# Mamba gated norm: adding the two squared tiles of a group on the Vector engine before the ones-matmul

A Trainium2 kernel in raw Bass, reviewed for correctness before it was run.

## The reference

~~~python
import math
import jax
import jax.numpy as jnp
from jax import lax
import numpy as np
D_MODEL = 1024
BATCH = 1
SEQ = 256
DEPTH = 4
CHUNK = 64
N_MIXERS = 3
N_LAYERS_A = (DEPTH + 2) // 3
N_LAYERS_B = (DEPTH + 1) // 3
N_LAYERS_C = DEPTH // 3
RMS_EPS = 1e-6
N_MOD = 6
D_FF = -(-8 * D_MODEL // (3 * 256)) * 256
M_D_INNER = 2 * D_MODEL
M_HEAD_DIM = 64
M_HEADS = M_D_INNER // M_HEAD_DIM
M_GROUPS = 8
M_D_STATE = 128
M_D_CONV = 4
M_CONV_DIM = M_D_INNER + 2 * M_GROUPS * M_D_STATE
M_D_IN_PROJ = M_D_INNER + M_CONV_DIM + M_HEADS
R_HEAD_DIM = 64
R_HEADS = D_MODEL // R_HEAD_DIM
R_DECAY_LORA = max(32, int(round(1.8 * D_MODEL ** 0.5 / 32)) * 32)
R_AAA_LORA = max(32, int(round(1.8 * D_MODEL ** 0.5 / 32)) * 32)
R_GATE_LORA = max(32, int(round(0.6 * D_MODEL ** 0.8 / 32)) * 32)
R_GN_EPS = 64e-5
F_HEAD_DIM = 64
F_HEADS = D_MODEL // F_HEAD_DIM
Q_BLOCK = 128
kernel_name = 'hybrid_ssd_rwkv7_fox_adaln_trunk'
def rms_norm(x, w, eps=RMS_EPS):
    xf = x.astype(jnp.float32)
    y = xf * lax.rsqrt(jnp.mean(xf * xf, axis=-1, keepdims=True) + eps)
    return (y * w.astype(jnp.float32)).astype(x.dtype)
def causal_depthwise_conv(u, w, b):
    k = w.shape[0]
    out = lax.conv_general_dilated(
        u, w[:, None, :], window_strides=(1,), padding=[(k - 1, 0)],
        dimension_numbers=('NWC', 'WIO', 'NWC'), feature_group_count=u.shape[-1])
    return out + b
def segsum(a):
    t = a.shape[-1]
    a_rep = jnp.broadcast_to(a[..., None], a.shape + (t,))
    a_rep = jnp.where(jnp.tril(jnp.ones((t, t), bool), -1), a_rep, 0.0)
    ss = jnp.cumsum(a_rep, axis=-2)
    return jnp.where(jnp.tril(jnp.ones((t, t), bool)), ss, -jnp.inf)
def ssd_chunked(x, dt, A, Bm, Cm):
    b, s, h, p = x.shape
    g, n = Bm.shape[-2:]
    j = h // g
    nc = s // CHUNK
    xd = (x.astype(jnp.float32) * dt[..., None]).reshape(b, nc, CHUNK, g, j, p)
    a = (dt * A).reshape(b, nc, CHUNK, g, j).transpose(0, 3, 4, 1, 2)
    Bc = Bm.astype(jnp.float32).reshape(b, nc, CHUNK, g, n)
    Cc = Cm.astype(jnp.float32).reshape(b, nc, CHUNK, g, n)
    a_cs = jnp.cumsum(a, axis=-1)
    Lmat = jnp.exp(segsum(a))
    scores = jnp.einsum('bclgn,bcmgn->bgclm', Cc, Bc)
    y_diag = jnp.einsum('bgclm,bgjclm,bcmgjp->bclgjp', scores, Lmat, xd)
    decay_states = jnp.exp(a_cs[..., -1:] - a_cs)
    states = jnp.einsum('bclgn,bgjcl,bclgjp->bcgjpn', Bc, decay_states, xd)
    chunk_decay = jnp.exp(a_cs[..., -1])
    def step(carry, inp):
        st, dec = inp
        return carry * dec[..., None, None] + st, carry
    init = jnp.zeros((b, g, j, p, n), jnp.float32)
    _, prev = lax.scan(step, init, (jnp.moveaxis(states, 1, 0), jnp.moveaxis(chunk_decay, -1, 0)))
    prev = jnp.moveaxis(prev, 0, 1)
    y_off = jnp.einsum('bclgn,bcgjpn,bgjcl->bclgjp', Cc, prev, jnp.exp(a_cs))
    return (y_diag + y_off).reshape(b, s, h, p).astype(x.dtype)
def mamba2_mixer(h, in_w, conv_w, conv_b, dt_bias, A_log, d_skip, norm_w, out_w):
    b, s, _ = h.shape
    zxbcdt = h @ in_w
    z, xbc, dt = jnp.split(zxbcdt, [M_D_INNER, M_D_INNER + M_CONV_DIM], axis=-1)
    xbc = jax.nn.silu(causal_depthwise_conv(xbc, conv_w, conv_b))
    xs, Bm, Cm = jnp.split(xbc, [M_D_INNER, M_D_INNER + M_GROUPS * M_D_STATE], axis=-1)
    xs = xs.reshape(b, s, M_HEADS, M_HEAD_DIM)
    Bm = Bm.reshape(b, s, M_GROUPS, M_D_STATE)
    Cm = Cm.reshape(b, s, M_GROUPS, M_D_STATE)
    dt = jax.nn.softplus((dt + dt_bias).astype(jnp.float32))
    A = -jnp.exp(A_log.astype(jnp.float32))
    y = ssd_chunked(xs, dt, A, Bm, Cm) + xs * d_skip[:, None]
    yg = (y.reshape(b, s, M_D_INNER) * jax.nn.silu(z)).reshape(b, s, M_GROUPS, -1)
    yg = rms_norm(yg, norm_w.reshape(M_GROUPS, -1)).reshape(b, s, M_D_INNER)
    return yg @ out_w
def rwkv7_mixer(h, mix, w_rkv, w0, w1, w2, a0, a1, a2, g1, g2, k_k, k_a, r_k, lnx_w, lnx_b, out_w):
    b, s, d = h.shape
    f32 = jnp.float32
    dx = jnp.pad(h, ((0, 0), (1, 0), (0, 0)))[:, :-1] - h
    xs = h[None] + dx[None] * mix[:, None, None, :]
    r, k, v = jnp.einsum('nbsd,nde->nbse', xs[:3], w_rkv)
    w_log = -jax.nn.softplus(-(w0 + jnp.tanh(xs[3] @ w1) @ w2)) - 0.5
    decay = jnp.exp(-jnp.exp(w_log.astype(f32)))
    a = jax.nn.sigmoid(a0 + (xs[4] @ a1) @ a2)
    g = jax.nn.sigmoid(xs[5] @ g1) @ g2
    def heads(t):
        return t.reshape(b, s, R_HEADS, R_HEAD_DIM).astype(f32)
    kk = heads(k * k_k)
    kk = kk / jnp.maximum(jnp.linalg.norm(kk, axis=-1, keepdims=True), 1e-12)
    k = k * (1 + (a - 1) * k_a)
    rh, kh, vh, ah, wh = heads(r), heads(k), heads(v), heads(a), heads(decay)
    def step(state, inp):
        r_t, w_t, k_t, v_t, kk_t, bb_t = inp
        sa = jnp.einsum('bhij,bhj->bhi', state, -kk_t)
        state = (state * w_t[:, :, None, :] + sa[..., None] * bb_t[:, :, None, :]
                 + v_t[..., None] * k_t[:, :, None, :])
        return state, jnp.einsum('bhij,bhj->bhi', state, r_t)
    tm = lambda t: jnp.moveaxis(t, 1, 0)
    s0 = jnp.zeros((b, R_HEADS, R_HEAD_DIM, R_HEAD_DIM), f32)
    _, y = lax.scan(step, s0, (tm(rh), tm(wh), tm(kh), tm(vh), tm(kk), tm(kk * ah)))
    y = jnp.moveaxis(y, 0, 1)
    mu = jnp.mean(y, axis=-1, keepdims=True)
    var = jnp.mean(jnp.square(y - mu), axis=-1, keepdims=True)
    y = ((y - mu) * lax.rsqrt(var + R_GN_EPS)).reshape(b, s, d) * lnx_w + lnx_b
    bonus = jnp.sum(rh * kh * r_k, axis=-1, keepdims=True) * vh
    y = (y + bonus.reshape(b, s, d)).astype(h.dtype)
    return (y * g) @ out_w
def fox_mixer(h, qkvf_w, fgate_b, q_norm_w, k_norm_w, out_w):
    b, s, d = h.shape
    proj = h @ qkvf_w
    q, k, v, f = jnp.split(proj, [d, 2 * d, 3 * d], axis=-1)
    q = rms_norm(q.reshape(b, s, F_HEADS, F_HEAD_DIM), q_norm_w).transpose(0, 2, 1, 3)
    k = rms_norm(k.reshape(b, s, F_HEADS, F_HEAD_DIM), k_norm_w).transpose(0, 2, 1, 3)
    v = v.reshape(b, s, F_HEADS, F_HEAD_DIM).transpose(0, 2, 1, 3)
    log_f = jax.nn.log_sigmoid((f + fgate_b).astype(jnp.float32))
    cum = jnp.cumsum(log_f, axis=1).transpose(0, 2, 1)
    scale = F_HEAD_DIM ** -0.5
    outs = []
    for qb in range(s // Q_BLOCK):
        q0 = qb * Q_BLOCK
        kend = q0 + Q_BLOCK
        logits = jnp.einsum('bhqd,bhkd->bhqk', q[:, :, q0:kend], k[:, :, :kend]).astype(jnp.float32) * scale
        logits = logits + cum[:, :, q0:kend, None] - cum[:, :, None, :kend]
        mask = (q0 + jnp.arange(Q_BLOCK))[:, None] >= jnp.arange(kend)[None, :]
        p = jax.nn.softmax(jnp.where(mask, logits, -jnp.inf), axis=-1)
        outs.append(jnp.einsum('bhqk,bhkd->bhqd', p.astype(v.dtype), v[:, :, :kend]))
    o = jnp.concatenate(outs, axis=2).transpose(0, 2, 1, 3).reshape(b, s, d)
    return o @ out_w
def swiglu_ffn(h, w1, w3, w2):
    return (jax.nn.silu(h @ w1) * (h @ w3)) @ w2
def setup_inputs(seed: int = 0) -> dict:
    key = jax.random.key(seed)
    keys = jax.random.split(key, 48)
    counter = [0]
    f32 = jnp.float32
    def nk():
        counter[0] += 1
        return keys[counter[0] - 1]
    def nrm(shape, scale):
        return jax.random.normal(nk(), shape, f32) * scale
    def unif(shape, lo, hi):
        return jax.random.uniform(nk(), shape, f32, lo, hi)
    D = D_MODEL
    na, nb, nc = N_LAYERS_A, N_LAYERS_B, N_LAYERS_C
    inv = lambda n: n ** -0.5
    x = nrm((BATCH, SEQ, D), 1.0)
    c = nrm((BATCH, D), 1.0)
    ada_w = nrm((DEPTH, D, N_MOD * D), 0.1 * inv(D))
    ada_b = nrm((DEPTH, N_MOD * D), 0.02)
    norm1_w = 1.0 + nrm((DEPTH, D), 0.02)
    norm2_w = 1.0 + nrm((DEPTH, D), 0.02)
    ffn_w1 = nrm((DEPTH, D, D_FF), inv(D))
    ffn_w3 = nrm((DEPTH, D, D_FF), inv(D))
    ffn_w2 = nrm((DEPTH, D_FF, D), inv(D_FF))
    m_in_w = nrm((na, D, M_D_IN_PROJ), inv(D))
    m_conv_w = nrm((na, M_D_CONV, M_CONV_DIM), inv(M_D_CONV))
    m_conv_b = nrm((na, M_CONV_DIM), 0.02)
    dt0 = jnp.exp(unif((na, M_HEADS), math.log(1e-3), math.log(1e-1)))
    m_dt_bias = dt0 + jnp.log(-jnp.expm1(-dt0))
    m_A_log = jnp.log(unif((na, M_HEADS), 1.0, 16.0))
    m_D = 1.0 + nrm((na, M_HEADS), 0.1)
    m_norm_w = 1.0 + nrm((na, M_D_INNER), 0.02)
    m_out_w = nrm((na, M_D_INNER, D), inv(M_D_INNER))
    r_mix = unif((nb, 6, D), 0.0, 1.0)
    r_w_rkv = nrm((nb, 3, D, D), inv(D))
    r_w0 = unif((nb, D), -6.0, 1.0)
    r_w1 = nrm((nb, D, R_DECAY_LORA), inv(D))
    r_w2 = nrm((nb, R_DECAY_LORA, D), 0.5 * inv(R_DECAY_LORA))
    r_a0 = nrm((nb, D), 0.1)
    r_a1 = nrm((nb, D, R_AAA_LORA), inv(D))
    r_a2 = nrm((nb, R_AAA_LORA, D), 0.5 * inv(R_AAA_LORA))
    r_g1 = nrm((nb, D, R_GATE_LORA), inv(D))
    r_g2 = nrm((nb, R_GATE_LORA, D), inv(R_GATE_LORA))
    r_k_k = 0.85 + nrm((nb, D), 0.02)
    r_k_a = 1.0 + nrm((nb, D), 0.02)
    r_r_k = nrm((nb, R_HEADS, R_HEAD_DIM), 0.1)
    r_lnx_w = 1.0 + nrm((nb, D), 0.02)
    r_lnx_b = nrm((nb, D), 0.02)
    r_out_w = nrm((nb, D, D), inv(D))
    f_qkvf_w = nrm((nc, D, 3 * D + F_HEADS), inv(D))
    f_fgate_b = unif((nc, F_HEADS), 1.0, 5.0)
    f_q_norm_w = 1.0 + nrm((nc, F_HEAD_DIM), 0.02)
    f_k_norm_w = 1.0 + nrm((nc, F_HEAD_DIM), 0.02)
    f_out_w = nrm((nc, D, D), inv(D))
    return {
        'x': x, 'c': c, 'ada_w': ada_w, 'ada_b': ada_b,
        'norm1_w': norm1_w, 'norm2_w': norm2_w,
        'ffn_w1': ffn_w1, 'ffn_w3': ffn_w3, 'ffn_w2': ffn_w2,
        'm_in_w': m_in_w, 'm_conv_w': m_conv_w, 'm_conv_b': m_conv_b,
        'm_dt_bias': m_dt_bias, 'm_A_log': m_A_log, 'm_D': m_D,
        'm_norm_w': m_norm_w, 'm_out_w': m_out_w,
        'r_mix': r_mix, 'r_w_rkv': r_w_rkv, 'r_w0': r_w0, 'r_w1': r_w1, 'r_w2': r_w2,
        'r_a0': r_a0, 'r_a1': r_a1, 'r_a2': r_a2, 'r_g1': r_g1, 'r_g2': r_g2,
        'r_k_k': r_k_k, 'r_k_a': r_k_a, 'r_r_k': r_r_k,
        'r_lnx_w': r_lnx_w, 'r_lnx_b': r_lnx_b, 'r_out_w': r_out_w,
        'f_qkvf_w': f_qkvf_w, 'f_fgate_b': f_fgate_b,
        'f_q_norm_w': f_q_norm_w, 'f_k_norm_w': f_k_norm_w, 'f_out_w': f_out_w,
    }
def reference(x, c, ada_w, ada_b, norm1_w, norm2_w, ffn_w1, ffn_w3, ffn_w2,
              m_in_w, m_conv_w, m_conv_b, m_dt_bias, m_A_log, m_D, m_norm_w, m_out_w,
              r_mix, r_w_rkv, r_w0, r_w1, r_w2, r_a0, r_a1, r_a2, r_g1, r_g2,
              r_k_k, r_k_a, r_r_k, r_lnx_w, r_lnx_b, r_out_w,
              f_qkvf_w, f_fgate_b, f_q_norm_w, f_k_norm_w, f_out_w):
    cond = jax.nn.silu(c)
    ia = ib = ic = 0
    for i in range(DEPTH):
        mod = (cond @ ada_w[i] + ada_b[i])[:, None, :]
        sh1, sc1, gt1, sh2, sc2, gt2 = jnp.split(mod, N_MOD, axis=-1)
        h = rms_norm(x, norm1_w[i]) * (1 + sc1) + sh1
        kind = i % N_MIXERS
        if kind == 0:
            y = mamba2_mixer(h, m_in_w[ia], m_conv_w[ia], m_conv_b[ia], m_dt_bias[ia],
                             m_A_log[ia], m_D[ia], m_norm_w[ia], m_out_w[ia])
            ia += 1
        elif kind == 1:
            y = rwkv7_mixer(h, r_mix[ib], r_w_rkv[ib], r_w0[ib], r_w1[ib], r_w2[ib],
                            r_a0[ib], r_a1[ib], r_a2[ib], r_g1[ib], r_g2[ib],
                            r_k_k[ib], r_k_a[ib], r_r_k[ib], r_lnx_w[ib], r_lnx_b[ib], r_out_w[ib])
            ib += 1
        else:
            y = fox_mixer(h, f_qkvf_w[ic], f_fgate_b[ic], f_q_norm_w[ic], f_k_norm_w[ic], f_out_w[ic])
            ic += 1
        x = x + (1 + gt1) * y
        h = rms_norm(x, norm2_w[i]) * (1 + sc2) + sh2
        x = x + (1 + gt2) * swiglu_ffn(h, ffn_w1[i], ffn_w3[i], ffn_w2[i])
    return x
_drawn_inputs = setup_inputs
def setup_inputs(seed=0):
    import zlib
    import numpy as np
    out = dict(_drawn_inputs(seed))
    spreads = {}
    factors = {'r_w1': 4.009,
     'r_w2': 4.121,
     'r_a0': 2.889,
     'r_k_k': 8.0,
     'r_k_a': 4.964,
     'r_lnx_w': 6.085,
     'r_lnx_b': 5.798,
     'f_q_norm_w': 8.0,
     'f_k_norm_w': 8.0}
    for name, (base, spread) in spreads.items():
        noise = np.random.default_rng([zlib.crc32(name.encode()), seed]).standard_normal(out[name].shape)
        drawn = base * np.exp(spread * noise) if base else spread * noise
        out[name] = jnp.asarray(drawn.astype(out[name].dtype))
    for name, factor in factors.items():
        out[name] = (out[name] * factor).astype(out[name].dtype)
    return out
~~~

## The kernel before

This version passed the check below.

Parts that the change does not touch are left out, as marked.

~~~python
from contextlib import ExitStack
import math
import numpy as np
import concourse.bass as bass
from concourse import mybir
ALU = mybir.AluOpType
ACT = mybir.ActivationFunctionType
AX = mybir.AxisListType
F32 = mybir.dt.float32
F32R = mybir.dt.float32r
P = 128
D = 1024
S = 256
DEPTH = 4
KD = D // P
TT = S // P
NB = 512
DFF = 2816
KF = DFF // P
M_IN = 2048
M_KT = M_IN // P
M_XBC = 4096
M_G = 8
M_H = 32
HD = 64
R_H = 16
LORA = 64
LORA_G = 160
CH = 64
NC = S // CH
EPS = 1e-6
R_GN_EPS = 64e-5
E_HALF = math.exp(-0.5)
UNIT = 1024
SLOT = 2 * UNIT
RING = 4
UNITS = 5
NADA = 24
EARLY = 4
WOVEN = 4
REFILL = (5, 9, 13, 17, 21, 26)
BEFORE_SUMS = max(EARLY + 1, WOVEN + 2)
MIXER_REDUCED = {8: 2, 10: 3, 13: 4}
NEG = -1e30
VECTORS = [("c", KD), ("norm1_w", 4 * KD), ("norm2_w", 4 * KD), ("m_conv_w", 256), ("m_conv_b", 64),
           ("m_norm_w", 32), ("r_mix", 48), ("r_w0", 8), ("r_a0", 8), ("r_k_k", 8), ("r_k_a", 8),
           ("r_r_k", 8), ("r_lnx_w", 8), ("r_lnx_b", 8), ("ada_b", 192)]
COL = {}
# ... lines 49 to 52 left out
NVEC = _at
NVT = -(-NVEC // P)
N_ROWS = 1
VEC_LAYOUT = {"c": "a d -> (a d)", "ada_b": "a d -> (a d)", "norm1_w": "a d -> (a d)", "norm2_w": "a d -> (a d)", "m_conv_w": "a b d -> (a b d)",
# ... lines 57 to 69 left out
def trunk(nc, t, out):
    with ExitStack() as ctx:
        def sb(name, shape):
            return ctx.enter_context(nc.sbuf_tensor(name, shape, F32))
        def sem(name):
            return ctx.enter_context(nc.semaphore(name))
        base = -(-nc.sbuf_base // 32) * 32
        ARENA = 25600
# ... lines 78 to 89 left out
        ident = sb("ident", [P, P])
        ones = sb("ones", [P, P])
        halves = sb("halves", [P, P])
        upto = sb("upto", [P, 384])
# ... lines 94 to 96 left out
        ident_r = ctx.enter_context(nc.sbuf_tensor("ident_r", [P, P], F32R))
        neg_r = ctx.enter_context(nc.sbuf_tensor("neg_r", [P, P], F32R))
        sel_r = ctx.enter_context(nc.sbuf_tensor("sel_r", [P, M_H], F32R))
# ... lines 100 to 113 left out
        w_hi = ctx.enter_context(nc.sbuf_tensor("w_hi", [P, UNITS, UNIT], F32R))
        w_lo = ctx.enter_context(nc.sbuf_tensor("w_lo", [P, UNITS, UNIT], F32R))
        assert nc.sbuf_base == w_base + 4 * 2 * UNITS * UNIT
        wn_hi = ctx.enter_context(nc.sbuf_tensor("wn_hi", [P, KD, M_H], F32R))
        wn_lo = ctx.enter_context(nc.sbuf_tensor("wn_lo", [P, KD, M_H], F32R))
# ... lines 119 to 128 left out
        psum_acc = [ctx.enter_context(nc.psum_tensor(f"psum_acc{i}", [P, NB], F32)) for i in range(4)]
        psum_act = [ctx.enter_context(nc.psum_tensor(f"psum_act{i}", [P, NB], F32)) for i in range(2)]
        psum_dve = [ctx.enter_context(nc.psum_tensor(f"psum_dve{i}", [P, NB], F32)) for i in range(2)]
# ... lines 132 to 148 left out
        xd = carve(8192, TT, M_IN)
        sqz = carve(8192, M_KT, S)
        scT = carve(12288, M_G, 384)
        dec = carve(15744, 6, 384)
        def decay_place(h):
# ... lines 154 to 175 left out
        NE = 2 * R_H
# ... lines 177 to 183 left out
        r_key_query = arena[:, 6144:14336].rearrange("p (a x) -> p a x", a=2)
        r_T = {c: carve(24576 + 512 * (c - 1), KD, HD) for c in (1, 2)}
        r_St = {c: carve(6144 + 512 * (c - 1), KD, HD) for c in (1, 2, 3)}
        r_F1 = carve(7680, KD, HD)
        r_hid = carve(18432, 3, S)
        r_vt = hT[:, :, :].rearrange("p a b -> p (a b)").rearrange("p (t d) -> p t d", t=TT)
        r_bt = arena[:, 0:2048].rearrange("p (t d) -> p t d", t=TT)
        r_kt = arena[:, 4096:6144].rearrange("p (t d) -> p t d", t=TT)
        r_xsR, r_xsG = r_v, carve(21504, KD, S)
        r_raw, r_E = unsplit("r_raw", 4096, KD, S), unsplit("r_E", 6144, KD, S)
        r_gate = r_a
        r_hgS = sb("r_hgS", [P, 2, S])
        r_F2 = r_hgS[:, :, :].rearrange("p a (k d) -> p (a k) d", d=HD)
        part_rows = sb("part_rows", [P, S])
        act_full, act_free = sem("act_bank_full"), sem("act_bank_free")
        dve_full, dve_free = sem("dve_bank_full"), sem("dve_bank_free")
        aux_full, aux_free = sem("aux_bank_full"), sem("aux_bank_free")
        woven_full, woven_read = sem("woven_gates_full"), sem("woven_gates_read")
        acc_full, acc_free = sem("acc_full"), sem("acc_free")
        act_step, dve_step, pool_step = sem("act_step"), sem("dve_step"), sem("pool_step")
        landed = [sem(f"slot_landed{i}") for i in range(RING)]
        ada_used, unit_used = sem("ada_slot_used"), sem("unit_used")
        hi_ready, split_ready = sem("unit_hi_ready"), sem("unit_split_ready")
        h_hi_ready, h_split, g_hi_ready, g_split = sem("h_hi_ready"), sem("h_split"), sem("g_hi_ready"), sem("g_split")
        ident_ready = sem("identity_ready")
        wn_split = sem("narrow_weight_split")
        vcol_ready = sem("vectors_ready")
        consts, vec_landed, x_landed, row_landed = sem("consts"), sem("vectors_landed"), sem("x_landed"), sem("rows_landed")
        first_tap = sem("conv_first_tap")
        masks_ready, nbias_landed = sem("masks_ready"), sem("narrow_bias_landed")
        selectors_ready, pieces_ready = sem("selectors_ready"), sem("sum_pieces_ready")
        c_landed, qkw_landed, d_landed, dskip_ready = sem("c_landed"), sem("qk_norm_landed"), sem("d_skip_landed"), sem("d_skip_ready")
        cond_ready, seventh_ready = sem("cond_ready"), sem("seventh_tile_updated")
        mod_ready = [sem(f"mod_ready{i}") for i in range(2)]
        pair_added = sem("square_pair_added")
        nsq_ready, rstd_ready, t_ready, h_ready = sem("norm_squares_ready"), sem("rstd_ready"), sem("scaled_ready"), sem("h_ready")
        rows_act, rows_dve = sem("rows_from_act"), sem("rows_from_dve")
        wdt_landed = sem("narrow_weight_landed")
        dt_e, decay_ready = sem("dt_e"), sem("decay_rates_ready")
        xbc_silu, a_ready, gmat_ready = sem("xbc_silu"), sem("log_decay_ready"), sem("gmat_ready")
        z_ready, yz_ready, sq_ready, rs_ready, yn_ready = (sem("z_ready"), sem("yz_ready"), sem("sq_ready"),
                                                          sem("rs_ready"), sem("yn_ready"))
        yn_done = sem("yn_done")
        f_sq, f_rs, f_qk = sem("fox_sq"), sem("fox_rs"), sem("fox_qk_ready")
        f_max, f_exp, f_norm = sem("fox_max"), sem("fox_exp"), sem("fox_pair_normed")
        f_out_hi = sem("fox_result_hi")
        xs_ready, xk_ready, k_scaled = sem("rwkv_xs_ready"), sem("rwkv_key_input_ready"), sem("rwkv_key_scaled")
        r_v2a, r_a2v = sem("rwkv_dve_to_act"), sem("rwkv_act_to_dve")
        r_v2p, r_a2p, inverse_ready = sem("rwkv_dve_to_pe"), sem("rwkv_act_to_pe"), sem("rwkv_first_inverse_ready")
        out_landed = sem("out_landed")
        r_gated = sem("rwkv_result_gated")
        gate_weighted = sem("rwkv_gate_weighted")
        ry_hi_ready, ry_split = sem("rwkv_y_hi_ready"), sem("rwkv_y_split")
        block = ctx.enter_context(nc.Block())
        loads, key_of = [], {}
        def add(key, *parts):
            key_of[key] = len(loads)
            loads.append(parts)
        def slot(n):
            return ring[:, n % RING, :]
        def rows(w, n0, nn):
            return w[:, n0:n0 + nn].rearrange("(k p) n -> p k n", p=P)
        unit_of, n_units = {}, [0]
        def split(key, *parts):
            add(key, *parts)
            unit_of[key_of[key]] = n_units[0]
            n_units[0] += 2
        def load_ada(l, i):
            m, k = divmod(i, 4)
            add(("ada", l, i), (slice(0, SLOT), t["ada_w"][l][256 * k:256 * k + 256, m * D:(m + 1) * D].rearrange(
                "(k p) n -> p k n", p=P), P, D))
        def load_cols(how, key, w, n0):
            how(key, (slice(0, SLOT), rows(w, n0, 256), P, 256))
        def load_down(how, key, w, i):
            how((*key, i), (slice(0, SLOT), w[256 * i:256 * i + 256, :].rearrange("(k p) n -> p k n", p=P), P, D))
        def ffn_parts(l):
            return [(l, 5)] + ([(l + 1, m) for m in (2, 3, 4, 0, 1)] if l + 1 < DEPTH else [])
        def ffn_reduced(l):
            return [(k, part) for k, part in zip((2, 4, 6, 8, 11, 16), ffn_parts(l)) if part[1] != 2]
        def load_ffn(l):
            pending = [(pl, 4 * m + k) for pl, m in ffn_parts(l) for k in range(4)]
            for i in range(KF // 2):
                for m, w in enumerate(("ffn_w1", "ffn_w3")):
                    load_cols(split, ("up", l, i, m), t[w][l], i * 256)
                    if pending and i and not (m and i % 4 == 3):
                        load_ada(*pending.pop(0))
            for i in range(KF // 2):
# ... lines 271 to 335 left out
        def _(pe):
# ... lines 337 to 375 left out
            def all_read_out():
                if jobs["act"]:
                    pe.wait_ge(act_free, jobs["act"])
                if jobs["dve"]:
                    pe.wait_ge(dve_free, jobs["dve"])
            def mm(o, l, r, start=True, stop=True):
                return nc.tensor.matmul(o, l, r, start=start, stop=stop, skip_group_check=True)
            def tr(o, i, n=P):
                return nc.tensor.transpose(o, i, ident[0:n, 0:n])
# ... lines 385 to 391 left out
            def freed(key, who):
                release[key_of[key]] = ({"act": act_full, "dve": dve_full}[who], jobs[who])
            def mm3(o, l, r, start=True, stop=True):
                mm(o, l[0], r[0], start, False)
                mm(o, l[0], r[1], False, False)
# ... lines 397 to 409 left out
            def down(key, nk, rhs, between, ready=None):
# ... lines 411 to 431 left out
                for f in range(KD):
                    o, fs = place(f)
                    for k, stop in zip(range(2), (False, True)):
                        last = mm3(o, (w[k][0][:, fs], w[k][1][:, fs]), rhs(ends[k]), False, stop)
                    if f % 2:
# ... lines 437 to 520 left out
            def reduce_part(l, m):
# ... lines 522 to 524 left out
                for k in range(KD):
                    last = mm(b[:, k:k + 1], v[:, k * P:(k + 1) * P], ones[:, 0:1])
                close_bank("dve", last)
            def part_as_rows(l, m):
# ... lines 529 to 531 left out
                for j in range(4):
                    last = mm(b[32 * j:32 * j + 32, 0:S], ones[:, 0:32], v[:, j * S:(j + 1) * S])
                count["rows copied"] = close_bank("act", last)
            def rows_as_columns():
# ... lines 536 to 557 left out
            def norm(l, which):
                bank = []
                def pair(j):
                    if not bank:
                        bank.append(open_bank("act"))
                    added = count["down"] and j < 2
                    if added:
                        pe.wait_ge(pair_added, 2 * (count["down"] - 1) + j + 1)
                    for k in (2 * j,) if added else (2 * j, 2 * j + 1):
                        if not added:
                            pe.wait_ge(nsq_ready, 5 * norms[0] + (j + 1 if j < 3 else k - 2))
                        last = mm(bank[0][:, 0:S], ones[:, :], nsq[:, k, :], k == 0, k == KD - 1)
                    if j < 3:
                        return
# ... lines 572 to 604 left out
            def mamba(o):
                pe.wait_ge(wn_split, 1 if o == 0 else 3)
                note(("conv", o))
                for i in range(16):
                    two_tiles("dve") if i else first_tiles("dve", narrow=True)
                    if i == 1:
                        narrow(m_narrow, jobs["act"], M_H)
# ... lines 612 to 630 left out
                def score(g):
                    b = open_bank("act")
                    mm(b[:, 0:256], xbcT[:, 16 + g, 0:P], xbcT[:, 24 + g, :])
                    close_bank("act", mm(b[:, 256:384], xbcT[:, 16 + g, P:S], xbcT[:, 24 + g, P:S]))
                for j in range(8):
                    b = open_bank("dve")
                    for tt in range(TT):
                        for u in range(2):
                            last = tr(b[:, (2 * tt + u) * P:(2 * tt + u + 1) * P], xbcT[:, 2 * j + u, tt * P:(tt + 1) * P])
                    close_bank("dve", last)
                    if j == 1:
                        running_sums(dtv[:, 4], M_H, 1 if o == 0 else 3)
                        pe.wait_ge(xbc_silu, 16 * o + 16)
                    if j >= 2:
                        score(j - 2)
                    if j == 5:
                        rows_at = sum_rows(m_pieces, 1 + o * 2)
                    weave(2)
                for g in (6, 7):
                    score(g)
                    weave(2)
                note(("head", o))
                for h in range(M_H + 4):
                    if h < M_H:
                        if h == 0:
                            pe.wait_ge(selectors_ready, 3)
                            read_out("dve", rows_at)
                        b = open_bank("act")
                        this = sel_r[0:96, h:h + 1].broadcast_to([96, P])
                        mm(b[:, 0:384], this, m_rows[0:96, :], True, False)
                        close_bank("act", mm(on_diagonals(b), neg_r[:, :], repeated(ident_r), False, True))
                        weave(1)
                    if h >= 4 and h % 2 == 0:
                        p = (h - 4) // 2
                        pe.wait_ge(gmat_ready, M_H // 2 * o + p + 1)
                        b = open_bank("dve")
                        for tt in range(TT):
                            for q in range(2):
                                hh, oo = 2 * p + q, slice(HD * q, HD * q + HD)
                                last = mm(b[oo, tt * P:256], xd[:, tt, hh * HD:(hh + 1) * HD], dec[:, decay_place(hh), 256 * tt:256 + 128 * tt], tt == 0, tt == 1)
                        close_bank("dve", last)
                note(("z", o))
                def square_sums(g):
                    pe.wait_ge(sq_ready, M_G * o + g + 1)
                    b = open_bank("act")
                    mm(b[:, 0:256], ones[:, :], sqz[:, 2 * g, :], True, False)
                    close_bank("act", mm(b[:, 0:256], ones[:, :], sqz[:, 2 * g + 1, :], False, True))
                def normed(k):
                    if 1 <= k <= M_G - EARLY:
                        square_sums(EARLY + k - 1)
                    if o == 0:
                        reduced_at(k, {at: (0, m) for at, m in MIXER_REDUCED.items()})
                    pe.wait_ge(yn_ready, M_G * o + k // 2 + 1)
                for i in range(WOVEN, BEFORE_SUMS):
                    two_tiles("act")
                    note(("zdone", o, i))
                for g in range(EARLY):
                    square_sums(g)
                for i in range(BEFORE_SUMS, M_G):
                    two_tiles("act")
                    note(("zdone", o, i))
                pe.wait_ge(woven_read, WOVEN * (o + 1))
                down(("mout", o), M_KT, lambda k: (y_hi[:, k, :], y_lo[:, k, :]), norm(3 * o, 1), normed)
            def fox():
                pe.wait_ge(wn_split, 2)
                note("fox")
                def head_sums(j):
                    pe.wait_ge(f_sq, j + 1)
                    b = open_bank("dve")
                    close_bank("dve", mm(b[:, :], halves[:, :], fsq[:, j % 2, :]))
                for i in range(8):
                    if i == 0:
                        copied = jobs["act"] + 1
                        first_tiles("act", narrow=True)
                    else:
                        two_tiles("act")
                    if i == 1:
                        narrow(f_narrow, copied, R_H)
                    if i == 6:
                        running_sums(ffv[:, 3], R_H, 2)
                    if i:
                        head_sums(i - 1)
                head_sums(7)
                value_job = {}
                def value_steps(n0, n1):
                    if n0 == 0:
                        value_job["bank"] = open_bank("dve")
                        value_job["first"] = count["unit"] % UNITS
                        for u in range(2):
                            next_unit()
# ... lines 721 to 748 left out
                def heads(p):
                    if p < R_H // 2:
# ... lines 751 to 753 left out
                        for q in range(2):
                            this = sel_r[0:96, 2 * p + q:2 * p + q + 1].broadcast_to([96, P])
                            mm(b[q][:, 0:384], this, f_rows[0:96, :], True, False)
                            mm(on_diagonals(b[q]), ident_r[:, :], repeated(neg_r), False, False)
                        last = [None, None]
                        for qs, cs, ks in ((slice(0, P), slice(0, P), slice(0, P)), (slice(P, S), slice(P, 384), slice(0, S))):
                            for q in range(2):
                                rr = slice(HD * q, HD * q + HD)
                                last[q] = mm(b[q][:, cs], fqk[rr, 0, p, qs], fqk[rr, 1, p, ks], False, True)
                        close_two("aux", *last)
                    if 1 <= p <= 3:
# ... lines 765 to 789 left out
            def rwkv():
# ... lines 791 to 880 left out
                def each(who, pair, lh, rh):
                    b, last = open_two(who), [None, None]
                    for turn in range(2):
                        for e in range(8):
                            for s in range(2):
                                pr = half(turn ^ s)
                                E = 8 * (2 * pair + s) + e
# ... lines 888 to 907 left out
                def product(lv, pair):
# ... lines 909 to 914 left out
                    for i in range(8):
                        for odd in range(2):
                            E = 16 * pair + 2 * i + odd
# ... lines 918 to 920 left out
                    for s in range(2):
                        b = open_bank("act")
                        for m in range(4):
                            E = 8 * (2 * pair + s) + 2 * m
# ... lines 925 to 936 left out
                def gate_pair(j):
# ... lines 938 to 942 left out
                    for u in range(2):
                        last = mm(b[:, u * S:(u + 1) * S], slot(n)[0:32, 1024:2048][:, cc[u]], r_hgS[0:32, 1, :], False, True)
                    mark["gate", j] = close_bank("act", last)
                def between_pairs(lv):
# ... lines 947 to 989 left out
                for pair in range(2):
                    pe.wait_ge(aux_free, grown[pair])
                    for hf, who in enumerate(("act", "dve")):
                        b, last = open_two(who), [None, None]
                        for turn in range(2):
                            for e in range(4):
                                for s in range(2):
                                    pr = half(turn ^ s)
                                    E = 8 * (2 * pair + s) + 4 * hf + e
# ... lines 999 to 1021 left out
                G, H = by_entry(r_GH[:, :, 0, :]), by_entry(r_GH[:, :, 1, :])
# ... lines 1023 to 1115 left out
        def _(dve):
            V = nc.vector
            counts = {}
            job = [0]
            def tell(ins, s=dve_step, hold=True):
                counts[s.name] = counts.get(s.name, 0) + 1
                ins.then_inc(s, 1)
                if hold:
                    dve.wait_ge(s, counts[s.name])
            def take():
# ... lines 1126 to 1145 left out
            def adaln(l, i):
# ... lines 1147 to 1149 left out
                for k in range(2):
                    for hf in range(2):
# ... lines 1152 to 1159 left out
                        if k == 1 and hf == 1:
                            tell(ins, ada_used, hold=False)
                        else:
                            counts["dve_step"] = counts.get("dve_step", 0) + 1
# ... lines 1164 to 1168 left out
            def stream(until):
                if not rwkv_done[0]:
                    until = min(until, before_rwkv)
                while at["load"] < len(loads):
                    n = at["load"]
                    if n in unit_of:
                        while at["unit"] < unit_of[n] + 2:
# ... lines 1176 to 1182 left out
                            if len(raw.shape) == 3:
                                o, hi = (v.rearrange("p (k c) -> p k c", k=KD) for v in (o, hi))
                            tell(V.tensor_tensor(o, raw, hi, ALU.subtract), split_ready, hold=False)
                            at["unit"] += 1
                        release[n] = (split_ready, unit_of[n] + 2)
# ... lines 1188 to 1202 left out
            rwkv_done = [False]
            def reduced_part(l, m, turned=True):
                def pairs(v):
                    return v.rearrange("p (j h) -> p j h", h=2)
# ... lines 1207 to 1235 left out
            def norm(l, which):
# ... lines 1237 to 1240 left out
                def low(k):
                    dve.wait_ge(h_hi_ready, KD * split_norms[0] + k + 1)
                    tell(V.scalar_tensor_tensor(out=h_lo[:, k, :], in0=hT[:, k, :], scalar=mcol[:, 16 * which + k:16 * which + k + 1],
                                                in1=h_hi2[which][:, k, :].bitcast(F32), op0=ALU.add, op1=ALU.subtract), h_split, hold=False)
                for k in range(KD):
                    tell(V.scalar_tensor_tensor(out=hT[:, k, :], in0=x[:, k, :], scalar=nsc[:, which, k:k + 1], in1=rstd[:, :],
                                                op0=ALU.mult, op1=ALU.mult), t_ready, hold=False)
                if splits:
                    for k in range(KD):
# ... lines 1250 to 1256 left out
            def residual(g, units):
                for j in range(4):
                    dve.wait_ge(acc_full, 4 * res[0] + j + 1)
                    for u in range(2):
                        k = 2 * j + u
                        tell(V.scalar_tensor_tensor(out=x[:, k, :], in0=psum_acc[j][:, u * S:(u + 1) * S], scalar=gate[:, g, k:k + 1],
                                                    in1=x[:, k, :], op0=ALU.mult, op1=ALU.add),
                             acc_free if u else seventh_ready if j == 3 else dve_step, hold=False)
                    if j in (1, 2) and res[0] + 1 < 2 * DEPTH:
                        k = 2 * j - 2
                        dve.wait_ge(nsq_ready, 5 * norms[0] + j)
                        tell(V.tensor_tensor(nsq[:, k, :], nsq[:, k, :], nsq[:, k + 1, :], ALU.add), pair_added, hold=False)
                stream(units)
                res[0] += 1
            def ffn(l):
                f0 = first_unit("up", l, 0, 0)
                def low(i):
                    v = slice(2 * i, 2 * i + 2)
                    dve.wait_ge(g_hi_ready, KF // 2 * l + i + 1)
                    tell(V.tensor_tensor(flat(g_lo[:, v, :]), gx[:, i % 3, :], flat(g_hi[:, v, :]).bitcast(F32), ALU.subtract), g_split, hold=False)
                stream(f0 + UNITS)
                for i in range(KF // 2):
# ... lines 1279 to 1292 left out
            def mamba(o):
# ... lines 1294 to 1325 left out
                                              b[:, tt * 256:(tt + 1) * 256].rearrange("p (h d) -> p h d", h=4),
                                              dtv[:, 3, tt, 4 * j:4 * j + 4].unsqueeze(2).broadcast_to([P, 4, HD]), ALU.mult)
                        give(ins) if tt else tell(ins)
                    if j == 1:
                        sum_pieces(dtv[:, 0], dtv[:, 2], m_pieces, M_H, (-1.0, 1.0), dtv[:, 1])
                    if j == 5:
                        sum_rows(m_rows)
                    if j == 4:
                        stream(f0 + 36)
                    if j == 7:
                        stream(f0 + 37)
                a0 = mark[("head", o)][0]
                def pair_out(p):
                    b = take()
                    give(V.scalar_tensor_tensor(out=xbcT[:, p, :], in0=xbcT[:, p, :], scalar=dskip[:, o, p:p + 1],
                                                in1=b[:, 0:256], op0=ALU.mult, op1=ALU.add))
                for h in range(0, M_H, 2):
                    if h >= 4:
                        pair_out((h - 4) // 2)
                    dve.wait_ge(act_free, a0 + h + 2)
                    v = dec[:, decay_place(h):decay_place(h) + 2, :]
                    tell(V.tensor_tensor(v, v, scT[:, h // 4, :].unsqueeze(1).broadcast_to([P, 2, 384]), ALU.mult), gmat_ready)
                    for r in REFILL:
                        if r in (h, h + 1):
                            stream(f0 + 32 + UNITS + 1 + REFILL.index(r))
                pair_out(14)
                pair_out(15)
                def gated(g):
                    stream(f0 + 32 + 2 * g + UNITS)
                    if g < WOVEN:
                        dve.wait_ge(woven_read, WOVEN * o + g + 1)
                    else:
                        dve.wait_ge(act_free, mark[("zdone", o, g)][0])
                    tell(V.tensor_tensor(flat(xbcT[:, 2 * g:2 * g + 2, :]), flat(xbcT[:, 2 * g:2 * g + 2, :]), zs[:, g % 2, :], ALU.mult), yz_ready)
                def normed(g):
                    dve.wait_ge(rs_ready, M_G * o + g + 1)
                    for u in range(2):
                        c = 2 * g + u
                        tell(V.scalar_tensor_tensor(out=xbcT[:, c, :], in0=xbcT[:, c, :], scalar=col("m_norm_w", o * 16 + c),
                                                    in1=rsm[:, g % 2, :], op0=ALU.mult, op1=ALU.mult), yn_done if u else dve_step)
                    v = slice(2 * g, 2 * g + 2)
                    tell(V.tensor_copy(flat(y_hi[:, v, :]), flat(xbcT[:, v, :])))
                    tell(V.tensor_tensor(flat(y_lo[:, v, :]), flat(xbcT[:, v, :]), flat(y_hi[:, v, :]).bitcast(F32), ALU.subtract), yn_ready)
                m0 = first_unit("mout", o, 0)
                for g in range(BEFORE_SUMS):
                    gated(g)
                for g in range(BEFORE_SUMS - EARLY):
                    normed(g)
                for g in range(BEFORE_SUMS, M_G):
                    normed(g - EARLY)
                    gated(g)
                stream(m0 + UNITS)
                for g in range(EARLY, M_G):
                    normed(g)
                    stream(m0 + UNITS + g - EARLY)
                for k, m in MIXER_REDUCED.items() if o == 0 else ():
                    stream(m0 + min(k + 1, M_KT - 3) + UNITS)
                    reduced_part(0, m)
                stream(m0 + M_KT + UNITS - 3)
            def fox():
                f0 = first_unit("qkv", 0)
                stream(f0 + UNITS)
                tell(V.memset(f_pieces[:, :, :].bitcast(F32), 0.0))
                def scaled(i):
                    dve.wait_ge(f_rs, i + 1)
                    m, j = i // 4, i % 4
                    v = flat(fqk[:, m, 2 * j:2 * j + 2, :])
                    tell(V.scalar_tensor_tensor(out=v, in0=v, scalar=qkw[:, m:m + 1], in1=frs[:, i % 2, :], op0=ALU.mult, op1=ALU.mult), f_qk)
                for i in range(8):
                    stream(f0 + 2 * i + 2 + UNITS)
                    if i == 4:
                        dve.wait_ge(dt_e, 2)
                        tell(V.scalar_tensor_tensor(out=ffv[:, 3], in0=ffv[:, 0], scalar=0.0, in1=ffv[:, 2], op0=ALU.min, op1=ALU.subtract), a_ready)
                    if i == 5:
                        sum_pieces(ffv[:, 0], ffv[:, 2], f_pieces, R_H, (1.0, -1.0))
                    b = take()
                    give(V.tensor_copy(frs[:, i % 2, :], b[:, :]))
                    if i:
                        scaled(i - 1)
                def values_out(i):
                    b = take()
                    give(V.tensor_copy(fv[:, :, 256 * i:256 * i + 256], b[:, :].rearrange("p (t d) -> p t d", t=TT)))
                for i in range(3):
                    stream(f0 + 16 + 2 * i + UNITS)
                    if i == 0:
                        scaled(7)
                    values_out(i)
                x0 = mark["foxaux"]
                spans = slice(0, P), slice(P, 384)
                for p in range(R_H // 2 + 4):
                    if p < R_H // 2:
                        for h in (2 * p, 2 * p + 1):
                            dve.wait_ge(aux_full, x0 + h + 1)
                            for blk, r in enumerate(spans):
                                tell(V.tensor_reduce(fst[:, 1, blk, h:h + 1], psum_acc[(x0 + h) % 4][:, r], AX.X, ALU.max, negate=True),
                                     f_max if blk else dve_step)
                    if p == 3:
# ... lines 1423 to 1440 left out
            def rwkv():
# ... lines 1442 to 1512 left out
                def both(pair, near, near_mask, far):
                    for i in range(2):
                        for q in range(2):
                            b = take_aux()[:, :].rearrange("p (e a d) -> p e a d", e=4, a=2)
                            E = slice(8 * (2 * pair + q) + 4 * i, 8 * (2 * pair + q) + 4 * i + 4)
# ... lines 1518 to 1578 left out
                shifted(1)
                rwkv_done[0] = True
                for c, rest in ((1, r_F1), (2, r_F2)):
                    stream(rout0 + c)
# ... lines 1583 to 1609 left out
                def low(j):
                    v = slice(2 * j, 2 * j + 2)
                    dve.wait_ge(ry_hi_ready, j + 1)
                    tell(V.tensor_tensor(flat(ry_lo[:, v, :]), flat(r_k[:, v, :]), flat(ry_hi[:, v, :]).bitcast(F32), ALU.subtract), ry_split, hold=False)
                centred(0)
                centred(1)
# ... lines 1616 to 1657 left out
        def _(act):
            A = nc.scalar.activation
            counts = {}
            job = [0]
            def tell(ins, s=act_step, hold=True):
                counts[s.name] = counts.get(s.name, 0) + 1
                ins.then_inc(s, 1)
                if hold:
                    act.wait_ge(s, counts[s.name])
            def take():
# ... lines 1668 to 1699 left out
            def norm(l, which):
                for j in range(3):
                    if norms[0]:
                        act.wait_ge(acc_free, 4 * norms[0] - 3 + j)
                    tell(A(flat(nsq[:, 2 * j:2 * j + 2, :]), flat(x[:, 2 * j:2 * j + 2, :]), ACT.Square), nsq_ready, hold=False)
                if norms[0]:
                    act.wait_ge(seventh_ready, norms[0])
                tell(A(nsq[:, 6, :], x[:, 6, :], ACT.Square), nsq_ready, hold=False)
                if norms[0]:
                    act.wait_ge(acc_free, 4 * norms[0])
                tell(A(nsq[:, 7, :], x[:, 7, :], ACT.Square), nsq_ready, hold=False)
                b = take()
                give(A(rstd[:, :], b[:, 0:S], ACT.Ln, scale=1.0 / D, bias=epsc[:, 0:1]))
# ... lines 1713 to 1716 left out
                for k in range(KD):
                    act.wait_ge(t_ready, KD * norms[0] + k + 1)
                    shift = mcol[:, 16 * which + k:16 * which + k + 1]
                    if (l, which) == (1, 0):
                        tell(A(hT[:, k, :], hT[:, k, :], ACT.Identity, bias=shift), h_ready, hold=False)
                    else:
                        tell(A(h_hi2[which][:, k, :], hT[:, k, :], ACT.Identity, bias=shift), h_hi_ready, hold=False)
                norms[0] += 1
            def ffn(l):
# ... lines 1726 to 1753 left out
            def mamba(o):
# ... lines 1755 to 1792 left out
                log_exp_table()
                for g in range(M_G):
                    b = take()
                    give(A(scT[:, g, :], b[:, 0:384], ACT.Copy))
# ... lines 1797 to 1806 left out
                def gated(g):
# ... lines 1808 to 1810 left out
                    if g >= 2:
                        act.wait_ge(yz_ready, M_G * o + g - 1)
                    if g < WOVEN:
                        act.wait_ge(woven_full, WOVEN * o + g + 1)
# ... lines 1815 to 1818 left out
                def squares(g):
                    act.wait_ge(yz_ready, M_G * o + g + 1)
                    tell(A(flat(sqz[:, 2 * g:2 * g + 2, :]), flat(xbcT[:, 2 * g:2 * g + 2, :]), ACT.Square), sq_ready)
                def inv_rms(g):
                    b = take()
                    if g >= 2:
                        act.wait_ge(yn_done, M_G * o + g - 1)
                    give(A(rsm[:, g % 2, :], b[:, 0:256], ACT.Ln, scale=1.0 / 256, bias=epsc[:, 0:1]))
                    tell(A(rsm[:, g % 2, :], rsm[:, g % 2, :], ACT.Exp, scale=-0.5), rs_ready)
                m0 = first_unit("mout", o, 0)
                for g in range(BEFORE_SUMS):
                    gated(g)
                    if g:
                        squares(g - 1)
                log_exp_table()
                for g in range(EARLY):
                    inv_rms(g)
                squares(BEFORE_SUMS - 1)
                for g in range(BEFORE_SUMS, M_G):
                    gated(g)
                    squares(g)
                log_exp_table()
                stream(m0 + UNITS)
                for g in range(EARLY, M_G):
                    inv_rms(g)
                    stream(m0 + UNITS + g - EARLY)
# ... lines 1845 to 1901 left out
            def rwkv():
# ... lines 1903 to 1956 left out
                def key_tokens():
                    for j in range(4):
                        b = take()
                        for q in range(2):
                            E = 16 * (j // 2) + 8 * q + 4 * (j % 2)
# ... lines 1962 to 1998 left out
                act.wait_ge(dve_full, mark["solved"])
                rwkv_done[0] = True
                stream(rout0 + 2)
                for k in range(KD):
# ... lines 2003 to 2085 left out
        def _(pool):
            G = nc.gpsimd
# ... lines 2088 to 2097 left out
            pool.dma_start(wnar[:, :, :], t["m_in_w"][0][:, M_IN + M_XBC:].rearrange("(k p) n -> p k n", p=P)).then_inc(wdt_landed, 16)
            done(G.memset(ones[:, :], 1.0))
            done(G.memset(halves[:, :], 0.0))
            done(G.memset(halves[0:64, 0:64], 1.0))
# ... lines 2102 to 2161 left out
_OUTS = [((1, S, D), 'float32')]
def kernel(**inputs):
# ... lines 2164 to 2169 left out
    for name in inputs:
        a = _np.ascontiguousarray(inputs[name])
        arrays[f"in_{name}_dram"] = a
        args[name] = nc.dram_tensor(f"in_{name}_dram", a.shape, _mybir.dt.from_np(a.dtype), kind="ExternalInput").ap()
    outs = []
    for i, (shape, dtype) in enumerate(_OUTS):
        dt = _mybir.dt.from_np(_np.dtype(dtype))
        outs.append(nc.dram_tensor(f"out_{i}_dram", shape, dt, kind="ExternalOutput").ap())
# ... lines 2178 to 2181 left out
~~~

## The change

Each Mamba group spans two 128-channel tiles, and its sum of squares took two accumulating ones-matmuls on the PE. The change has the Vector engine add the second squared tile into the first, in place, so the PE needs one matmul per group. A new semaphore, `sq_added`, tells the PE that a pair is ready in place of `sq_ready`. The additions sit between the Vector engine's gating and normalising steps, so that each follows the ScalarE squares it reads.

~~~diff
--- before.py
+++ after.py
@@ -223,8 +223,9 @@
         xbc_silu, a_ready, gmat_ready = sem("xbc_silu"), sem("log_decay_ready"), sem("gmat_ready")
         z_ready, yz_ready, sq_ready, rs_ready, yn_ready = (sem("z_ready"), sem("yz_ready"), sem("sq_ready"),
                                                           sem("rs_ready"), sem("yn_ready"))
         yn_done = sem("yn_done")
+        sq_added = sem("gated_square_pair_added")
         f_sq, f_rs, f_qk = sem("fox_sq"), sem("fox_rs"), sem("fox_qk_ready")
         f_max, f_exp, f_norm = sem("fox_max"), sem("fox_exp"), sem("fox_pair_normed")
         f_out_hi = sem("fox_result_hi")
         xs_ready, xk_ready, k_scaled = sem("rwkv_xs_ready"), sem("rwkv_key_input_ready"), sem("rwkv_key_scaled")
@@ -670,12 +671,11 @@
                                 last = mm(b[oo, tt * P:256], xd[:, tt, hh * HD:(hh + 1) * HD], dec[:, decay_place(hh), 256 * tt:256 + 128 * tt], tt == 0, tt == 1)
                         close_bank("dve", last)
                 note(("z", o))
                 def square_sums(g):
-                    pe.wait_ge(sq_ready, M_G * o + g + 1)
+                    pe.wait_ge(sq_added, M_G * o + g + 1)
                     b = open_bank("act")
-                    mm(b[:, 0:256], ones[:, :], sqz[:, 2 * g, :], True, False)
-                    close_bank("act", mm(b[:, 0:256], ones[:, :], sqz[:, 2 * g + 1, :], False, True))
+                    close_bank("act", mm(b[:, 0:256], ones[:, :], sqz[:, 2 * g, :]))
                 def normed(k):
                     if 1 <= k <= M_G - EARLY:
                         square_sums(EARLY + k - 1)
                     if o == 0:
@@ -1365,17 +1365,27 @@
                                                     in1=rsm[:, g % 2, :], op0=ALU.mult, op1=ALU.mult), yn_done if u else dve_step)
                     v = slice(2 * g, 2 * g + 2)
                     tell(V.tensor_copy(flat(y_hi[:, v, :]), flat(xbcT[:, v, :])))
                     tell(V.tensor_tensor(flat(y_lo[:, v, :]), flat(xbcT[:, v, :]), flat(y_hi[:, v, :]).bitcast(F32), ALU.subtract), yn_ready)
+                def added(g):
+                    dve.wait_ge(sq_ready, M_G * o + g + 1)
+                    tell(V.tensor_tensor(sqz[:, 2 * g, :], sqz[:, 2 * g, :], sqz[:, 2 * g + 1, :], ALU.add), sq_added, hold=False)
                 m0 = first_unit("mout", o, 0)
                 for g in range(BEFORE_SUMS):
                     gated(g)
+                    if g:
+                        added(g - 1)
                 for g in range(BEFORE_SUMS - EARLY):
                     normed(g)
+                    if g == 0:
+                        added(BEFORE_SUMS - 1)
                 for g in range(BEFORE_SUMS, M_G):
                     normed(g - EARLY)
+                    if g > BEFORE_SUMS:
+                        added(g - 1)
                     gated(g)
                 stream(m0 + UNITS)
+                added(M_G - 1)
                 for g in range(EARLY, M_G):
                     normed(g)
                     stream(m0 + UNITS + g - EARLY)
                 for k, m in MIXER_REDUCED.items() if o == 0 else ():
~~~

## The check

The check is the build for the chip, then a run in the instruction-level simulator with its race detector on. The run must end, and the outputs must be finite and agree with the reference within bounds. The ways it can end:

A. it passes
B. a data race: two accesses to the same memory (SBUF, PSUM or DRAM) that nothing orders, a PSUM bank conflict among them
C. a semaphore race: a wait that different increments can meet, or an increment or clear that is not ordered with a wait and can change what the wait sees
D. deadlock or hang: instructions wait on each other for ever, whether the build finds the cycle, the simulator stops, or the run times out
E. NaN or inf turns up in an output or on the way
F. wrong values: finite, but they differ from the reference by more than the check allows
G. a read of memory that was never written or still holds another tile's data, or an access out of bounds
H. the build refuses the kernel: no space, an operand or instruction that the hardware rules do not allow, or a check of the builder such as low-precision accumulation
I. the chip stops the program with an error

## The review, before the run

The constants give `BEFORE_SUMS = max(EARLY + 1, WOVEN + 2)` = max(5, 6) = 6, with `EARLY` = 4 and `M_G` = 8. The main risk is order. The Vector engine now waits for ScalarE's squares, while ScalarE already waits for the Vector engine's norms.

**Engine orders in the gated-norm section (o = 0)**
- ScalarE: gated 0, then (gated g, squares g-1) for g = 1..5. Next come inv_rms 0, 1, 2, 3, then squares 5, gated 6, squares 6, gated 7, squares 7, inv_rms 4..7.
- Vector: gated 0, then (gated g, added g-1) for g = 1..5. Next come normed 0, added 5, normed 1, normed 2, gated 6, normed 3, added 6, gated 7, added 7, normed 4..7.
- PE: z tiles 4 and 5, sums 0..3, z tiles 6 and 7, then `down` with sums 4..7.

**First loop: safe.** `added(g - 1)` waits for `squares(g - 1)`, which ScalarE issues after its `gated(g)`. That step needs the Vector engine's gated(g-2) and the z bank. For tile 5, the last weight unit comes from the stream in the Vector engine's gated(4), which precedes the added(3) and added(4) waits.

**`added(BEFORE_SUMS - 1)` after normed(0): least trusted.**
- `added(5)` executes `dve.wait_ge(sq_ready, M_G * o + g + 1)`, so it needs `sq_ready` ≥ 6.
- ScalarE has issued squares 0..4 by then, so the count is 5. The sixth is `squares(BEFORE_SUMS - 1)`, which stands after `for g in range(EARLY): inv_rms(g)`.
- In that loop, inv_rms(2) needs `yn_done` ≥ 1, and normed(0) supplies it.
- inv_rms(3) executes `act.wait_ge(yn_done, M_G * o + g - 1)`, so it needs `yn_done` ≥ 2. `normed` raises `yn_done` once per group, at `u` = 1, so the second increment belongs to normed(1).
- normed(1) stands after added(5) in the Vector engine's stream.

The cycle is therefore: Vector added(5) → ScalarE squares(5) → ScalarE inv_rms(3) → Vector normed(1) → Vector added(5). Vector stops with `sq_ready` = 5 and ScalarE stops with `yn_done` = 1.

Both waits are in program order on their engines, and no other visible instruction raises either semaphore. The `rsm[:, g % 2, :]` ring of two really needs the `yn_done` wait, so it is not a stray one. The old version had no `sq_ready` wait on the Vector engine, so normed(0) and normed(1) ran straight through.

The PE cannot break the cycle. After sums 0..3 it can at most run z tile 6, and its bank is read by a ScalarE step behind inv_rms(3). This happens in layer 0.

Placing added(5) after normed(1) would release inv_rms(3), and so squares(5).

**Checked and found sound**
- `sq_added` counts: eight increments per Mamba layer, in order 0..7, against waits for `M_G * o + g + 1`.
- added(6) and added(7): squares 6 and 7 need only gated 6 and 7, and no ScalarE wait between depends on a later norm.
- `sqz` data: ScalarE writes it, `sq_ready` orders the Vector add, and `sq_added` orders the PE read. `hold=False` is harmless here, since no Vector work touches the tiles of that pair again before a later held step.
- In-place add: input and output have the same pattern, all operands are float32 [128, 256], and both inputs start at partition 0.
- Matmul: the single call keeps the default `start=True, stop=True`, and the bank columns `0:256` match what inv_rms reads.
- Numerics: one fp32 add replaces one PSUM accumulation, so the difference is only rounding.
- Uninitialised reads: both tiles of each pair are written by one Square activation before the add.

Chances: A 2%, B 1%, C 1%, D 94%, E 0.5%, F 0.5%, G 0.5%, H 0.5%, I 0%.

Forecast: D.

## The result

The version deadlocked.

~~~text
DeadlockException: Deadlock detected!
simulate(): machine quiescent with 12 timeline(s) still parked — deadlock:
  core 0 I-15386: parked on SemWait { wait: SyncWait { sync_type: semaphore, id: 160, ant_name: Some("sq_ready"), wait_mode: sem_ge_imm, wait_value: Some(6), wait_reg: None }, receive_overhead_ns: 7 }
  core 0 I-15388: parked on DeviceAcquire { device: Engine { engine: DVE, component: WAIT_STAGE }, role: OTHER, parts: DeviceParts { mask: 65535, mode: 0 } }
  core 0 I-15390: parked on DeviceAcquire { device: Engine { engine: DVE, component: WAIT_STAGE }, role: OTHER, parts: DeviceParts { mask: 65535, mode: 0 } }
  core 0 I-15392: parked on DeviceAcquire { device: Engine { engine: DVE, component: WAIT_STAGE }, role: OTHER, parts: DeviceParts { mask: 65535, mode: 0 } }
  core 0 I-15394: parked on DeviceAcquire { device: Engine { engine: DVE, component: WAIT_STAGE }, role: OTHER, parts: DeviceParts { mask: 65535, mode: 0 } }
  core 0 I-15396: parked on DeviceAcquire { device: Engine { engine: DVE, component: WAIT_STAGE }, role: OTHER, parts: DeviceParts { mask: 65535, mode: 0 } }
  core 0 I-1674: parked on SemWait { wait: SyncWait { sync_type: semaphore, id: 101, ant_name: Some("act_bank_free"), wait_mode: sem_ge_imm, wait_value: Some(60), wait_reg: None }, receive_overhead_ns: 12 }
  core 0 I-19591: parked on SemWait { wait: SyncWait { sync_type: semaphore, id: 163, ant_name: Some("yn_done"), wait_mode: sem_ge_imm, wait_value: Some(2), wait_reg: None }, receive_overhead_ns: 8 }
  core 0 I-19593: parked on DeviceAcquire { device: Engine { engine: Activation, component: WAIT_STAGE }, role: OTHER, parts: DeviceParts { mask: 65535, mode: 0 } }
  core 0 I-19595: parked on DeviceAcquire { device: Engine { engine: Activation, component: WAIT_STAGE }, role: OTHER, parts: DeviceParts { mask: 65535, mode: 0 } }
  core 0 I-22749: parked on SemWait { wait: SyncWait { sync_type: semaphore, id: 109, ant_name: Some("acc_free"), wait_mode: sem_ge_imm, wait_value: Some(4), wait_reg: None }, receive_overhead_ns: 8 }
  core 0 I-22838: parked on SemWait { wait: SyncWait { sync_type: semaphore, id: 120, ant_name: Some("unit_split_ready"), wait_mode: sem_ge_imm, wait_value: Some(48), wait_reg: None }, receive_overhead_ns: 0 }
  Core 0: ACT waits for DVE, DVE waits for ACT.
  Core 0: ACT is stuck at I-19591 (Activation, kernel.py:1836): yn_done (Sem163) is 1 and must be >= 2. DVE I-15390 (TensorScalarPtr, kernel.py:1364) would add 1, but comes 2 instructions after I-15386, where DVE is stuck; 14 more instructions would add to it.
[cut]
~~~

## The repair

A later version passed the same check. Against the failing version:

~~~diff
--- before.py
+++ after.py
@@ -1370,20 +1370,19 @@
                     dve.wait_ge(sq_ready, M_G * o + g + 1)
                     tell(V.tensor_tensor(sqz[:, 2 * g, :], sqz[:, 2 * g, :], sqz[:, 2 * g + 1, :], ALU.add), sq_added, hold=False)
                 m0 = first_unit("mout", o, 0)
                 for g in range(BEFORE_SUMS):
                     gated(g)
                     if g:
                         added(g - 1)
                 for g in range(BEFORE_SUMS - EARLY):
                     normed(g)
-                    if g == 0:
-                        added(BEFORE_SUMS - 1)
+                added(BEFORE_SUMS - 1)
                 for g in range(BEFORE_SUMS, M_G):
                     normed(g - EARLY)
                     if g > BEFORE_SUMS:
                         added(g - 1)
                     gated(g)
                 stream(m0 + UNITS)
                 added(M_G - 1)
                 for g in range(EARLY, M_G):
                     normed(g)
~~~

## Why

**The fault.** The change gives the Vector engine a wait it did not have in the shown code: `dve.wait_ge(sq_ready, M_G * o + g + 1)` inside `added`. One call of it stands too early in the Vector engine's stream:

```
for g in range(BEFORE_SUMS - EARLY):
    normed(g)
    if g == 0:
        added(BEFORE_SUMS - 1)
```

`BEFORE_SUMS` is max(4 + 1, 4 + 2) = 6 and `EARLY` is 4, so the loop makes two trips. The order on the Vector engine is normed(0), added(5), normed(1).

On ScalarE the order is squares(0) to squares(4), then `for g in range(EARLY): inv_rms(g)`, then `squares(BEFORE_SUMS - 1)`. So squares(5) stands behind inv_rms(3).

With o = 0 the events are these.

1. ScalarE has issued squares 0 to 4, so by the code `sq_ready` stands at 5.
2. Vector runs normed(0), and `yn_done` becomes 1.
3. Vector reaches added(5) and needs `sq_ready` ≥ 0 + 5 + 1 = 6. The tool shows this wait at I-15386.
4. ScalarE passes inv_rms(2), which needs `yn_done` ≥ 1. At inv_rms(3), `act.wait_ge(yn_done, M_G * o + g - 1)` needs 2. The tool says `yn_done (Sem163) is 1 and must be >= 2`.

Vector waits for squares(5), which follows ScalarE's stop. ScalarE waits for normed(1), which follows Vector's stop.

The tool's counts agree. DVE I-15390, which would raise `yn_done`, comes two instructions after I-15386: normed(1) has one product for `u` = 0 and one for `u` = 1, and only the second tells `yn_done`. The total also fits: two Mamba layers of eight groups make 16 increments, which are 1 done, I-15390, and "14 more". So the stop is in the first Mamba layer.

**The repair.** It takes added(5) out of the loop and places it after both trips. The order becomes normed(0), normed(1), added(5). Apart from the holds on its own steps, normed(1) waits for `rs_ready` ≥ 2, from inv_rms(1), which stands before ScalarE's stop. It raises `yn_done` to 2, inv_rms(3) goes on, squares(5) raises `sq_ready` to 6, and added(5) is satisfied.

This cures the cycle, and no wait is removed or weakened. Dropping the `yn_done` wait instead would let inv_rms(3) overwrite `rsm[:, 1, :]` before normed(1) had read it (not run).

The rest of the change has no part in the deadlock and stands in the passing version: the `sq_added` semaphore, the single matmul in `square_sums`, the in-place add, and the other calls of `added`.

**Not settled.** The report is cut. It names no engine for the waits on `act_bank_free`, `acc_free` and `unit_split_ready`. They can be consequences of the stopped pair, and the tool's own summary, as far as it is printed, names only ACT and DVE, but their own chains are not shown. The printed value of `sq_ready` is not shown either; 5 comes from the code.

## On a chip

It would very likely hang on a chip too, since both waits are ordinary semaphore waits in two engines' fixed streams and neither can ever be met. This rests on the code and on the Trainium skill's page "Debugging Trainium Hangs", which lists unsatisfiable semaphore waits among the causes of a hang; no chip run is shown.

## The review in hindsight

The review was right in letter and in cause. The deciding step was to write out both engines' orders with `BEFORE_SUMS` = 6, and then to ask where `squares(5)` stands on ScalarE when Vector reaches `added(5)`. It stood behind inv_rms(3), whose `yn_done` threshold of 2 belongs to normed(1), one step after the new wait.

It forecast the end state as "Vector stops with `sq_ready` = 5 and ScalarE stops with `yn_done` = 1". The tool confirms the `yn_done` value and both thresholds.

Its remark that "Placing added(5) after normed(1) would release inv_rms(3), and so squares(5)" is the repair that passed. The items it listed as sound are all kept in the passing version.

## What to carry to other kernels

When a change gives one engine a new wait on a second engine's result, and the second engine already waits on the first, write both streams out in order with the loop bounds put in. For each new wait, find the increment that meets it and check that nothing before that increment waits, directly or through a third engine, for work placed after the new wait. A two-deep buffer such as `rsm` lets the producer run only two groups ahead, so the wait that guards its reuse is the first one to look at. Here the new wait moved later together with the add that needs it, past work that does not touch `sqz`, so no ordering was lost; removing the reuse wait would have lost one. Such a move needs its own check, because whatever waits for the moved step now waits longer and can close another cycle.
